# A change to a kernel

A Trainium2 kernel in Tile for eight cores. Each change is traced through the code before it is run; then its result is given, and at the end why.

## The inputs

From the reference program:

~~~python
D_MODEL = 2048
BATCH = 1
SEQ = 512
DEPTH = 1
PLE_DIM = 256
RMS_EPS = 1e-6
N_HEADS = 16
QK_NOPE_DIM = 128
QK_ROPE_DIM = 64
V_HEAD_DIM = 128
QK_HEAD_DIM = QK_NOPE_DIM + QK_ROPE_DIM
Q_LORA_RANK = 768
KV_LORA_RANK = 512
ROPE_THETA = 10000.0
Q_BLOCK = 128
D_RNN = D_MODEL
RNN_BLOCKS = 16
RNN_BLOCK_DIM = D_RNN // RNN_BLOCKS
CONV_WIDTH = 4
LRU_C = 8.0
PEER_HEADS = 8
N_KEYS = 128
N_EXPERTS = N_KEYS * N_KEYS
PEER_QUERY_DIM = 256
PEER_HALF = PEER_QUERY_DIM // 2
PEER_TOPK = 16
PEER_CHUNK = 128
IN_SPLITS = (Q_LORA_RANK, KV_LORA_RANK, QK_ROPE_DIM, D_RNN, D_RNN, D_MODEL, D_MODEL)
IN_WIDTH = Q_LORA_RANK + KV_LORA_RANK + QK_ROPE_DIM + 2 * D_RNN + 2 * D_MODEL
kernel_name = 'hybrid_mla_rglru_peer_block'
~~~

The reference program's inputs, by name, type and shape, before any split over the cores:

~~~text
x: bfloat16 [1, 512, 2048]
p: bfloat16 [1, 1, 512, 256]
attn_norm: bfloat16 [1, 2048]
w_in: bfloat16 [1, 2048, 9536]
b_gate: bfloat16 [1, 4096]
q_norm: bfloat16 [1, 768]
w_uq: bfloat16 [1, 768, 3072]
kv_norm: bfloat16 [1, 512]
w_ukv: bfloat16 [1, 512, 4096]
w_attn_o: bfloat16 [1, 2048, 2048]
conv_w: bfloat16 [1, 4, 2048]
conv_b: bfloat16 [1, 2048]
w_rg_a: bfloat16 [1, 16, 128, 128]
b_rg_a: bfloat16 [1, 16, 128]
w_rg_x: bfloat16 [1, 16, 128, 128]
b_rg_x: bfloat16 [1, 16, 128]
lru_lambda: bfloat16 [1, 2048]
w_rnn_o: bfloat16 [1, 2048, 2048]
w_out: bfloat16 [1, 2048, 2048]
ffn_norm: bfloat16 [1, 2048]
w_peer_q: bfloat16 [1, 2048, 2048]
peer_subkeys: bfloat16 [1, 8, 2, 128, 128]
peer_u: bfloat16 [1, 16384, 2048]
peer_v: bfloat16 [1, 16384, 2048]
ple_norm: bfloat16 [1, 2048]
w_ple_gate: bfloat16 [1, 2048, 2048]
w_ple_proj: bfloat16 [1, 256, 2048]
final_norm: bfloat16 [2048]
~~~

## The kernel

This version passes the check below. Parts that the changes do not touch are left out, as marked.

~~~python
import numpy as np
import ml_dtypes
from contextlib import ExitStack
from concourse import bass, mybir
from concourse.kernels.custom_comms.mesh import (
    tile_mesh_allgather_device,
    tile_mesh_alltoall_device,
)
from concourse.libnrt import PhysicalAddress, get_dma_mask_from_physical, logical_to_physical_core_id
AX = ("core_a", "core_b", "hbm")
def input_shard_spec():
    return {
        "w_uq": (None, None, AX),
        "w_ukv": (None, None, AX),
        "q_norm": (None, AX),
        "kv_norm": (None, AX),
        "w_attn_o": (None, None, AX),
        "conv_w": (None, None, AX),
        "conv_b": (None, AX),
        "w_rg_a": (None, AX, None, None),
        "b_rg_a": (None, AX, None),
        "w_rg_x": (None, AX, None, None),
# ... lines 23 to 31 left out
def _tables():
    f32, f16, b16 = np.float32, np.float16, ml_dtypes.bfloat16
    p = np.arange(128)
    half = 32
    inv = 1.0 / (10000.0 ** (np.arange(half, dtype=f32) / half))
    ang = inv[p % half][:, None].astype(f32) * np.arange(512, dtype=f32)[None, :]
    cos = np.cos(ang).astype(f32)
    sin = np.sin(ang).astype(f32)
# ... lines 40 to 47 left out
    c16 = np.concatenate([np.eye(128, dtype=f32), pd, pr, np.full((128, 128), 1 / 16.0, f32), np.tile(p.astype(f32), (128, 1))], 1).astype(f16)
# ... lines 49 to 52 left out
    c32 = np.concatenate([blk, np.tile(np.arange(16, dtype=f32), (128, 1))], 1).astype(f32)
    io = (np.arange(8)[:, None, None] * 16 + np.arange(16)[None, None, :] + np.zeros((1, 128, 1))).astype(f32)
    return cs, c16, cb, c32, io
def kernel(tc, ins, outs):
    nc = tc.nc
    B16, F16, F32, U32 = mybir.dt.bfloat16, mybir.dt.float16, mybir.dt.float32, mybir.dt.uint32
    ALU = mybir.AluOpType
    ACT = mybir.ActivationFunctionType
    AXL = mybir.AxisListType
    G = [list(range(8))]
    out = outs[0]
    ds = bass.ds
    V, S, P_, T = nc.vector, nc.scalar, nc.gpsimd, nc.tensor
# ... lines 66 to 78 left out
    def bank(shape=None, dt=F32, name="b"):
        return ps.tile(shape or [128, 512], dt, tag="b", name=name)
    cnt = [0]
    def evac(o, i, scale=None):
        cnt[0] += 1
        if cnt[0] % 2:
            if scale is None:
                V.tensor_copy(o, i)
            else:
                V.tensor_scalar(out=o, in0=i, scalar1=scale, scalar2=None, op0=ALU.mult)
        else:
            if scale is None:
                S.copy(o, i)
            else:
                S.activation(o, i, ACT.Copy, scale=scale)
    SP, PE = mybir.EngineType.SP, mybir.EngineType.PE
    ms = ExitStack()
    ms.enter_context(tc.manual_schedule(engines={SP, PE}))
    c16 = con.tile([128, 640], F16, name="c16")
    cb = con.tile([128, 512], B16, name="cb")
    gn = con.tile([16, 128], B16, name="gn")
    sync.dma_start(out=cb[:, 0:128], in_=d_cb[:, 0:128])
    sync.dma_start(out=gn[:], in_=ins["attn_norm"][0].rearrange("(k p) -> k p", p=128))
    wrm = con.tile([128, 512], B16, name="wrm")
# ... lines 103 to 107 left out
    for t in range(4):
        x_ = big.tile([128, 2048], B16, tag=f"s{12 + t}", name=f"x{t}")
# ... lines 110 to 113 left out
    pid = nc.sync.partition_id()
    c32 = con.tile([128, 144], F32, name="c32")
    io = con.tile([128, 16], F32, name="io")
    gl = con.tile([8, 3, 256], B16, name="gl")
    S.preload_act_table_set("exp_and_others")
    id16, pd16, pr16, inv32, iota128 = (c16[:, i * 128:(i + 1) * 128] for i in range(5))
    idb, maskb, oneb, selb = (cb[:, i * 128:(i + 1) * 128] for i in range(4))
    blk, iota16 = c32[:, 0:128], c32[:, 128:144]
    hown = con.tile([128, 4, 256], F32, name="hown")
    xp = con.tile([128, 16, 64], F16, name="xp")
    prjT = con.tile([128, 16, 64], F16, name="prjT")
    one1p = con.tile([128, 1], F32, name="one1p")
    P_.memset(one1p[:], 1.0)
    mhalf = con.tile([128, 4], F32, name="mhalf")
    P_.memset(mhalf[:], -0.5)
    def rsqrt_small(dst, src, n):
        S.activation(dst, src, ACT.Ln)
        S.activation(dst, dst, ACT.Exp, scale=-0.5)
# ... lines 132 to 139 left out
    gb3 = con.tile([128, 3, 256], B16, name="gb3")
    def gains():
        for i in range(3):
            pb = bank([128, 256])
            T.matmul(pb[:], lhsT=selb[0:8, :], rhs=gl[:, i, :], start=True, stop=True)
            S.copy(gb3[:, i, :], pb[:])
    def own_stats(pool, ts, pin=lambda i: i):
        n = len(ts)
        ss = pool.tile([128, 4], F32, name="ssn", bufs=2)
        for t in ts:
            jk = pool.tile([128, 256], F16, name="jk", bufs=2)
            pin(S.activation(jk[:], hown[:, t, :], ACT.Square, accum_out=ss[:, t - ts[0]:t - ts[0] + 1]))
        pb = bank([128, 4])
        T.matmul(pb[:, 0:n], lhsT=blk, rhs=ss[:, 0:n], start=True, stop=True)
        rs = pool.tile([128, 4], F32, name="rsn", bufs=2)
        pin(V.tensor_scalar(out=rs[:, 0:n], in0=pb[:, 0:n], scalar1=1e-6, scalar2=None, op0=ALU.add))
        P_.tensor_tensor(out=rs[:, 0:n], in0=rs[:, 0:n], in1=mhalf[:, 0:n], op=ALU.pow)
        return rs
    def own_scale(pool, ts, rs, gi, dt=F16, name="xn", pin=lambda i: i):
        xn = pool.tile([128, len(ts), 256], dt, name=name, tag=f"{name}{len(ts)}")
        for i, t in enumerate(ts):
            pin(V.scalar_tensor_tensor(out=xn[:, i, :], in0=hown[:, t, :], scalar=rs[:, i:i + 1], in1=gb3[:, gi, :], op0=ALU.mult, op1=ALU.mult))
        return xn
    def own_T(xn, ts, dst, pin=lambda i: i):
        n = len(ts)
        pt = bank([128, 2, n, 128], F16)
        for h in range(2):
            for i in range(n):
                T.transpose(pt[:, h, i, :], xn[:, i, h * 128:(h + 1) * 128], id16)
        dv = dst.rearrange("p (b h) j -> p h b j", h=2)
        for h in range(2):
            pin((S.copy if h else V.tensor_copy)(dv[:, h, :, ts[0] * 16:(ts[0] + n) * 16].rearrange("p b j -> p j b"), pt[:, h].rearrange("p t (a b) -> p (t a) b", b=8)))
    def nat(ap):
        return ap.rearrange("p (r t a) -> p t r a", r=8, t=4)
    def nat_out(ap):
        return ap.rearrange("p (t r a) -> p t r a", r=8, t=4)
    uT = []
    uS = []
    def u_load(n):
        for e in range(len(uS), len(uS) + n):
            us = big.tile([128, 2048], B16, tag=f"s{e}", name=f"ut{e}")
            sync.dma_start(out=us[:], in_=ins["peer_u"][0, e * 128:(e + 1) * 128, :])
            uS.append(us)
    def u_tiles(n, pin=lambda i: i, act=False):
        for e in range(len(uT), len(uT) + n):
            us = uS[e]
            for h in range(2):
                pt = bank([128, 8, 128], B16)
                for k in range(8):
                    T.transpose(pt[:, k, :], us[:, (h * 8 + k) * 128:(h * 8 + k + 1) * 128], idb)
                pin((S.copy if h or act else V.tensor_copy)(us[:, h * 1024:(h + 1) * 1024], pt[:].rearrange("p k f -> p (k f)")))
            uT.append(us[:].rearrange("p (k f) -> p k f", k=16))
    win = ins["w_in"]
    wc = Bp.tile([128, 16, 224], B16, name="wc")
# ... lines 194 to 196 left out
    gqb = Bp.tile([96, 1], B16, name="gqb")
    sync.dma_start(out=gqb[:], in_=ins["q_norm"][0, :].rearrange("(p o) -> p o", o=1))
    gkb = Bp.tile([64, 1], B16, name="gkb")
    sync.dma_start(out=gkb[:], in_=ins["kv_norm"][0, :].rearrange("(p o) -> p o", o=1))
    wis = {}
    def win_load(gi, off):
        wi = Ap.tile([128, 16, 256], B16, name="wi", bufs=2)
        sync.dma_start(out=wi[:], in_=win[0, :, ds(pid * 256 + off, 256)].rearrange("(k p) f -> p k f", p=128))
        wis[gi] = wi
    win_load(0, 1344)
    nT = Ap.tile([128, 16, 512], F16, name="nT")
    gT = Up.tile([128, 16], F32, name="gT")
    kp = tc.keep_in_program_order
    sas = []
    dgs = []
    def x_square(t):
        sa = Up.tile([128, 1], F32, name="sa", bufs=4)
        sb_ = Up.tile([128, 1], F32, name="sb_", bufs=4)
        j1 = big.tile([128, 2048], B16, tag="s10", name="j1")
        j2 = big.tile([128, 2048], B16, tag="s11", name="j2")
        kp(S.activation(j1[:, 0:1536], xs[t][:, 0:1536], ACT.Square, accum_out=sa[:]))
        kp(V.scalar_tensor_tensor(out=j2[:, 0:512], in0=xs[t][:, 1536:2048], scalar=1.0, in1=xs[t][:, 1536:2048], op0=ALU.mult, op1=ALU.mult, accum_out=sb_[:]))
        sas.append((sa, sb_))
    def x_rms(t):
        sa, sb_ = sas[t]
        kp(V.tensor_tensor(out=sa[:], in0=sa[:], in1=sb_[:], op=ALU.add))
        kp(V.tensor_scalar(out=sa[:], in0=sa[:], scalar1=1.0 / 2048, scalar2=1e-6, op0=ALU.mult, op1=ALU.add))
        P_.tensor_tensor(out=sa[:], in0=sa[:], in1=mhalf[:, 0:1], op=ALU.pow)
    def x_diag(t):
        dg = Up.tile([128, 128], F16, name="dg", bufs=4)
        kp(V.tensor_scalar(out=dg[:], in0=id16, scalar1=sas[t][0][:], scalar2=None, op0=ALU.mult))
        dgs.append(dg)
    def x_T(t, kqs):
        for kq in kqs:
            pb = bank([128, 4, 128])
            for k in range(4):
                T.matmul(pb[:, k, :], lhsT=xs[t][:, (kq * 4 + k) * 128:(kq * 4 + k + 1) * 128], rhs=dgs[t][:], start=True, stop=True)
            if kq == 1 or (t, kq) == (3, 3):
                for k in range(4):
                    kp(S.activation(nT[:, kq * 4 + k, t * 128:(t + 1) * 128], pb[:, k, :], ACT.Copy, scale=gT[:, kq * 4 + k:kq * 4 + k + 1]))
            else:
                eng = V
                kp(eng.tensor_tensor(out=nT[:, kq * 4:kq * 4 + 4, t * 128:(t + 1) * 128], in0=pb[:],
                                   in1=gT[:, kq * 4:kq * 4 + 4].unsqueeze(2).to_broadcast([128, 4, 128]), op=ALU.mult))
# ... lines 241 to 243 left out
    pk = bank()
    def s1(pb, c0, c1, half):
        hs = slice(half * 256, half * 256 + 256)
        for k in range(16):
            T.matmul(pb[:, hs], lhsT=wc[:, k, c0:c1], rhs=nT[:, k, hs], start=(k == 0), stop=(k == 15))
# ... lines 249 to 271 left out
    cwb = Up.tile([128, 2, 4], B16, name="cwb")
    for j in range(4):
        sync.dma_start(out=cwb[:, :, j], in_=ins["conv_w"][0, j, :].rearrange("(m p) -> p m", p=128))
    vb = Up.tile([128, 8], B16, name="vb")
# ... lines 276 to 279 left out
    wra = Up.tile([128, 2, 128], B16, name="wra")
    sync.dma_start(out=wra[:], in_=ins["w_rg_a"][0].rearrange("m p f -> p m f"))
    wrx = Up.tile([128, 2, 128], B16, name="wrx")
    sync.dma_start(out=wrx[:], in_=ins["w_rg_x"][0].rearrange("m p f -> p m f"))
    cw = Up.tile([128, 2, 4], F32, name="cw")
    V.tensor_copy(cw[:], cwb[:])
    vf = Up.tile([128, 8], F32, name="vf")
    V.tensor_copy(vf[:], vb[:])
    hb = Up.tile([128, 4], F32, name="hb")
    V.tensor_scalar(out=hb[:], in0=vf[:, 2:6], scalar1=0.5, scalar2=None, op0=ALU.mult)
    lam = vf[:, 6:8]
    ab = Up.tile([128, 2], F32, name="ab")
    S.activation(ab[:], lam, ACT.Abs)
    S.activation(ab[:], ab[:], ACT.Exp, scale=-1.0)
    lp = Up.tile([128, 2], F32, name="lp")
    V.tensor_scalar(out=lp[:], in0=ab[:], scalar1=1.0, scalar2=None, op0=ALU.add)
    S.activation(lp[:], lp[:], ACT.Ln)
    rl = Up.tile([128, 2], F32, name="rl")
    V.tensor_scalar(out=rl[:], in0=lam, scalar1=-1.0, scalar2=0.0, op0=ALU.mult, op1=ALU.max)
    sp4 = Up.tile([128, 2], F32, name="sp4")
    V.tensor_tensor(out=sp4[:], in0=rl[:], in1=lp[:], op=ALU.add)
    nsp4 = Up.tile([128, 2], F32, name="nsp4")
    V.tensor_scalar(out=nsp4[:], in0=sp4[:], scalar1=-4.0, scalar2=None, op0=ALU.mult)
    V.tensor_scalar(out=sp4[:], in0=sp4[:], scalar1=4.0, scalar2=None, op0=ALU.mult)
# ... lines 304 to 309 left out
    cst = Bp.tile([128, 1024], F16, name="cst")
    sync.dma_start(out=cst[:], in_=d_cs[:, :])
    cosT, sinT = cst[:, 0:512], cst[:, 512:1024]
    gq = Bp.tile([96, 1], F32, name="gq")
    V.tensor_copy(gq[:], gqb[:])
    gk = Bp.tile([64, 1], F32, name="gk")
    V.tensor_copy(gk[:], gkb[:])
    payq = Bp.tile([96, 512], F16, name="payq")
    payk = Bp.tile([64, 512], F16, name="payk")
    pays = Bp.tile([16, 1024], F16, name="pays")
    glq = Bp.tile([128, 6, 512], F16, name="glq")
    glk = Bp.tile([128, 4, 512], F16, name="glk")
    gls = Bp.tile([128, 1024], F16, name="gls")
    V.tensor_scalar(out=payq[:], in0=pq[:], scalar1=gq[:], scalar2=None, op0=ALU.mult)
    tile_mesh_allgather_device(tc, glq[:], payq[:], "R (i j) f -> S (R i) j f", sizes={"j": 6}, replica_groups=G)
    sqq = Bp.tile([96, 512], B16, name="sqq")
    S.activation(sqq[:], pq[:], ACT.Square)
    sqk = Bp.tile([64, 512], B16, name="sqk")
    S.activation(sqk[:], pk[0:64, :], ACT.Square)
    V.tensor_scalar(out=payk[:], in0=pk[0:64, :], scalar1=gk[:], scalar2=None, op0=ALU.mult)
    tile_mesh_allgather_device(tc, glk[:], payk[:], "R (i j) f -> S (R i) j f", sizes={"j": 4}, replica_groups=G)
    krs = Bp.tile([128, 512], F16, name="krs")
    S.copy(krs[64:128, :], pk[64:128, :])
    wuq = Bp.tile([128, 6, 640], B16, name="wuq")
    sync.dma_start(out=wuq[:, :, 0:384], in_=ins["w_uq"][0].rearrange("(p r) f -> p r f", r=6))
    wukv = Bp.tile([128, 4, 512], B16, name="wukv")
    sync.dma_start(out=wukv[:], in_=ins["w_ukv"][0].rearrange("(p r) f -> p r f", r=4))
    for d_, s_, w_ in ((384, 160, 32), (416, 128, 32), (448, 352, 32), (480, 320, 32), (512, 128, 64), (576, 320, 64)):
        P_.tensor_copy(wuq[:, :, d_:d_ + w_], wuq[:, :, s_:s_ + w_])
    bgb = Up.tile([128, 4], B16, name="bgb")
    bgt = ins["b_gate"][0].rearrange("(g c p) -> c p g", g=2, p=128)
    sync.dma_start(out=bgb[:, 0:2], in_=ins["b_gate"][0, ds(pid * 256, 256)].rearrange("(m p) -> p m", p=128))
    sync.dma_start(out=bgb[:, 2:4], in_=ins["b_gate"][0, ds(pid * 256 + 2048, 256)].rearrange("(m p) -> p m", p=128))
    bgh = Up.tile([128, 4], F32, name="bgh")
    V.tensor_scalar(out=bgh[:], in0=bgb[:], scalar1=0.5, scalar2=None, op0=ALU.mult)
    xr = Cp.tile([128, 2, 516], F16, name="xr")
    V.memset(xr[:, :, 0:4], 0.0)
    gy = Cp.tile([128, 2, 512], F16, name="gy")
    tha = Cp.tile([128, 2, 512], F16, name="tha")
    thr = Cp.tile([128, 2, 512], F16, name="thr")
    def win_chain(gi, m, half, st):
        if half == 0:
            st[gi, m] = bank()
        pb = st[gi, m]
        for k in range(half * 8, half * 8 + 8):
            T.matmul(pb[:], lhsT=wis[gi][:, k, m * 128:(m + 1) * 128], rhs=nT[:, k, :], start=(k == 0), stop=(k == 15))
        if half == 0:
            return
        if gi == 0:
            V.tensor_copy(xr[:, m, 4:516], pb[:])
        elif gi == 1:
            kp(S.activation(gy[:, m, :], pb[:], ACT.Gelu_apprx_tanh))
        else:
            dst = tha if gi == 2 else thr
            S.activation(dst[:, m, :], pb[:], ACT.Tanh, bias=bgh[:, (gi - 2) * 2 + m:(gi - 2) * 2 + m + 1], scale=0.5)
    wst = {}
    win_load(2, 5440)
    win_load(3, 7488)
    xo = Up.tile([128, 4, 256], B16, name="xo")
    for t in range(4):
        sync.dma_start(out=xo[:, t, :], in_=ins["x"][0, ds(pid * 16 + t * 128, 16), :].rearrange("a (b c) -> (a b) c", c=256))
    P_.tensor_copy(hown[:], xo[:])
    sync.dma_start(out=io[:], in_=d_io[ds(pid, 1), :, :].rearrange("o p f -> (o p) f"))
    u_load(4)
    wpq = Qp.tile([128, 16, 256], B16, name="wpq", tag="wq")
    sync.dma_start(out=wpq[:], in_=ins["w_peer_q"][0].rearrange("(k p) f -> p k f", p=128))
    win_chain(0, 0, 0, wst)
    psq = bank([16, 512])
    T.matmul(psq[:], lhsT=oneb[0:96, 0:16], rhs=sqq[:], start=True, stop=True)
    V.tensor_scalar(out=pays[:, 0:512], in0=psq[:], scalar1=1.0 / 768, scalar2=None, op0=ALU.mult)
    psk = bank([16, 512])
    T.matmul(psk[:], lhsT=oneb[0:64, 0:16], rhs=sqk[:], start=True, stop=True)
    V.tensor_scalar(out=pays[:, 512:1024], in0=psk[:], scalar1=1.0 / 512, scalar2=None, op0=ALU.mult)
    tile_mesh_allgather_device(tc, gls[:], pays[:], "R k f -> S (R k) f", replica_groups=G)
    win_chain(0, 0, 1, wst)
    for gi, m in ((0, 1), (1, 0)):
        for half in range(2):
            win_chain(gi, m, half, wst)
    prq = bank()
    prk = bank()
    T.matmul(prq[:], lhsT=inv32, rhs=gls[:, 0:512], start=True, stop=True)
    T.matmul(prk[:], lhsT=inv32, rhs=gls[:, 512:1024], start=True, stop=True)
    rq = Bp.tile([128, 512], F32, name="rq")
    rk = Bp.tile([128, 512], F32, name="rk")
    V.tensor_scalar(out=rq[:], in0=prq[:], scalar1=1e-6, scalar2=None, op0=ALU.add)
    V.tensor_scalar(out=rk[:], in0=prk[:], scalar1=1e-6, scalar2=None, op0=ALU.add)
    kp(S.preload_act_table_set("natural_log_exp_and_others"))
    kp(S.activation(rq[:], rq[:], ACT.Ln))
    kp(S.activation(rk[:], rk[:], ACT.Ln))
    kp(S.activation(rq[:], rq[:], ACT.Exp, scale=-0.5))
    kp(S.activation(rk[:], rk[:], ACT.Exp, scale=-0.5))
    for half in range(2):
        win_chain(1, 1, half, wst)
    ypay = Up.tile([128, 2, 512], F16, name="ypay")
    tiny = con.tile([128, 1], F32, name="tiny")
    V.memset(tiny[:], 1e-18)
    rt = {}
    for m in range(2):
        xc, xc16, th, ti, tt_, dn = (big.tile([128, 2048] if n_ == "xc16" else [128, 1024], F16 if n_ == "xc16" else F32, tag=f"s{4 + m * 6 + i_}", name=f"{n_}{m}")[:, 0:512] for i_, n_ in enumerate(("xc", "xc16", "th", "ti", "tt", "dn")))
        aa = th
        rt[m] = (xc, ti, aa, tt_, dn)
        V.tensor_scalar(out=xc[:], in0=xr[:, m, 4:516], scalar1=cw[:, m, 3:4], scalar2=vf[:, m:m + 1], op0=ALU.mult, op1=ALU.add)
        for j in (2, 1, 0):
            V.scalar_tensor_tensor(out=xc[:], in0=xr[:, m, 1 + j:513 + j], scalar=cw[:, m, j:j + 1], in1=xc[:], op0=ALU.mult, op1=ALU.add)
        V.tensor_copy(xc16[:], xc[:])
        pa = bank()
        T.matmul(pa[:], lhsT=wra[:, m, :], rhs=xc16[:], start=True, stop=True)
        tc.keep_in_program_order(S.activation(th[:], pa[:], ACT.Tanh, bias=hb[:, m:m + 1], scale=0.5))
        px = bank()
        T.matmul(px[:], lhsT=wrx[:, m, :], rhs=xc16[:], start=True, stop=True)
        tc.keep_in_program_order(S.activation(ti[:], px[:], ACT.Tanh, bias=hb[:, 2 + m:3 + m], scale=0.5))
        tc.keep_in_program_order(S.activation(tt_[:], th[:], ACT.Tanh, bias=sp4[:, m:m + 1], scale=sp4[:, m:m + 1]))
# ... lines 422 to 427 left out
    def rg_tail(m):
        xc, ti, aa, tt_, dn = rt[m]
        V.tensor_tensor(out=tt_[:], in0=tt_[:], in1=dn[:], op=ALU.subtract)
        S.activation(tt_[:], tt_[:], ACT.Exp, scale=0.5)
        V.memset(tt_[:, 0:1], 1.0)
        V.scalar_tensor_tensor(out=ti[:], in0=ti[:], scalar=1.0, in1=xc[:], op0=ALU.add, op1=ALU.mult)
        V.scalar_tensor_tensor(out=tt_[:], in0=tt_[:], scalar=0.5, in1=ti[:], op0=ALU.mult, op1=ALU.mult)
        V.tensor_tensor_scan(out=dn[:], data0=aa[:], data1=tt_[:], initial=0.0, op0=ALU.mult, op1=ALU.add)
        V.tensor_tensor(out=ypay[:, m, :], in0=dn[:], in1=gy[:, m, :], op=ALU.mult)
    kp(S.preload_act_table_set("exp_and_others"))
    qn = Cp.tile([128, 2, 512], F16, name="qn")
    qcols = (0, 192)
    for h in range(2):
        pb = bank()
        for r in range(6):
            T.matmul(pb[:], lhsT=wuq[:, r, qcols[h]:qcols[h] + 128], rhs=glq[:, r, :], start=(r == 0), stop=(r == 5))
        V.tensor_tensor(out=qn[:, h, :], in0=pb[:], in1=rq[:], op=ALU.mult)
# ... lines 445 to 450 left out
    t1 = Bp.tile([128, 512], F32, name="t1")
    t2 = Bp.tile([128, 512], F32, name="t2")
    V.tensor_tensor(out=t1[:], in0=pe[:], in1=cosT, op=ALU.mult)
    V.tensor_tensor(out=t2[:], in0=pr[:], in1=sinT, op=ALU.mult)
    V.tensor_tensor(out=t1[:], in0=t1[:], in1=t2[:], op=ALU.add)
    qpe = Cp.tile([128, 512], F16, name="qpe")
    V.tensor_tensor(out=qpe[:], in0=t1[:], in1=rq[:], op=ALU.mult)
    pkd = bank()
    T.matmul(pkd[:], lhsT=pd16[64:128, :], rhs=krs[64:128, :], start=True, stop=True)
    pkr = bank()
    T.matmul(pkr[:], lhsT=pr16[64:128, :], rhs=krs[64:128, :], start=True, stop=True)
    t1 = Bp.tile([128, 512], F32, name="t1")
    t2 = Bp.tile([128, 512], F32, name="t2")
    V.tensor_tensor(out=t1[:], in0=pkd[:], in1=cosT, op=ALU.mult)
    V.tensor_tensor(out=t2[:], in0=pkr[:], in1=sinT, op=ALU.mult)
    kpe = Cp.tile([128, 512], F16, name="kpe")
    V.tensor_tensor(out=kpe[:], in0=t1[:], in1=t2[:], op=ALU.add)
    kn = Cp.tile([128, 2, 512], F16, name="kn")
    for h in range(2):
        pb = bank()
        for r in range(4):
            T.matmul(pb[:], lhsT=wukv[:, r, h * 256:h * 256 + 128], rhs=glk[:, r, :], start=(r == 0), stop=(r == 3))
        V.tensor_tensor(out=kn[:, h, :], in0=pb[:], in1=rk[:], op=ALU.mult)
    rkT = Bp.tile([128, 4], F32, name="rkT")
    prt = bank([128, 4])
    one1 = con.tile([1, 1], F32, name="one1")
    V.memset(one1[:], 1.0)
    for t in range(4):
        T.matmul(prt[:, t:t + 1], lhsT=rk[0:1, t * 128:(t + 1) * 128], rhs=one1[:], start=True, stop=True)
    V.tensor_copy(rkT[:], prt[:])
    vt = Cp.tile([128, 4, 256], F16, name="vt")
    wv = wukv[:].rearrange("p r (h c) -> p r h c", h=2)[:, :, :, 128:256]
    for t in range(4):
        pb = bank([128, 256])
        for r in range(4):
            T.matmul(pb[:], lhsT=glk[:, r, t * 128:(t + 1) * 128], rhs=wv[:, r], start=(r == 0), stop=(r == 3))
        V.tensor_scalar(out=vt[:, t, :], in0=pb[:], scalar1=rkT[:, t:t + 1], scalar2=None, op0=ALU.mult)
# ... lines 488 to 492 left out
    yg = Ep.tile([128, 8, 1024], F16, name="yg", tag="yg")
    wro = Ep.tile([128, 16, 256], B16, name="wro", tag="wro")
    sync.dma_start(out=wro[:], in_=ins["w_rnn_o"][0].rearrange("(k p) f -> p k f", p=128))
    u_load(8)
    SC = 192.0 ** -0.5
    opay = Dp.tile([128, 2, 512], F16, name="opay")
    PTs = [Dp.tile([128, 4, 512], F16, name=f"PT{h}") for h in range(2)]
    def att_a(h, i):
# ... lines 501 to 505 left out
        mx = Dp.tile([128, 1], F32, name="mx", bufs=3)
        V.reduce_max(out=mx[:], in_=sps[:, 0:n], axis=AXL.X)
        nm = Dp.tile([128, 1], F32, name="nm", bufs=3)
        V.tensor_scalar(out=nm[:], in0=mx[:], scalar1=-SC, scalar2=None, op0=ALU.mult)
        pr_ = Dp.tile([128, 512], F16, name="pr_", bufs=3)
        l = Dp.tile([128, 1], F32, name="l", bufs=3)
        S.activation(pr_[:, 0:n], sps[:, 0:n], ACT.Exp, bias=nm[:], scale=SC, accum_out=l[:])
        li = Dp.tile([128, 1], F32, name="li", bufs=3)
        V.reciprocal(li[:], l[:])
        pn = Dp.tile([128, 512], F16, name="pn", bufs=3)
        V.tensor_scalar(out=pn[:, 0:n], in0=pr_[:, 0:n], scalar1=li[:], scalar2=None, op0=ALU.mult)
        return pn
    def att_b(h, i, pn):
        ptp = bank([128, 4, 128], F16)
        for j in range(i + 1):
            T.transpose(ptp[:, j, :], pn[:, j * 128:(j + 1) * 128], id16)
        evac(PTs[h][:, 0:i + 1, i * 128:(i + 1) * 128], ptp[:, 0:i + 1, :])
    def att_pv(h):
        po = bank()
        for j in range(4):
            T.matmul(po[:, j * 128:512], lhsT=vt[:, j, h * 128:(h + 1) * 128], rhs=PTs[h][:, j, j * 128:512], start=(j == 0), stop=(j == 3))
        evac(opay[:, h, :], po[:])
    gains()
    fillers = [lambda gi=gi, m=m, half=half: win_chain(gi, m, half, wst) for gi in (2, 3) for m in range(2) for half in range(2)]
    fillers += [lambda: u_tiles(1)] * 2
    steps = [(h, i) for h in range(2) for i in range(4)]
    pend = None
    for h, i in steps:
# ... lines 534 to 541 left out
        if (h, i) == (0, 3):
            tile_mesh_allgather_device(tc, yg[:], ypay[:].rearrange("p h t -> p (h t)"), "R p f -> S p R f", replica_groups=G)
        if (h, i) == (1, 1):
            att_pv(0)
# ... lines 546 to 551 left out
    og = Ep.tile([128, 8, 1024], F16, name="og")
    tile_mesh_allgather_device(tc, og[:], opay[:].rearrange("p h t -> p (h t)"), "R p f -> S p R f", replica_groups=G)
    Dst.close()
    ast.close()
# ... lines 556 to 558 left out
    wao = Fp.tile([128, 16, 256], B16, name="wao")
    sync.dma_start(out=wao[:], in_=ins["w_attn_o"][0].rearrange("(k p) f -> p k f", p=128))
    wo = Ep.tile([128, 2, 2048], B16, name="wo", tag="wro")
    sync.dma_start(out=wo[:], in_=ins["w_out"][0].rearrange("(k p) f -> p k f", p=128))
    u_load(4)
    z = Fp.tile([128, 2, 512], F16, name="z")
# ... lines 565 to 567 left out
    for src, w, th_, nm_ in ((ygv, wro, thr, "zb"), (ogv, wao, tha, "za")):
        for m in range(2):
            zz = Fp.tile([128, 512], F32, name=nm_, bufs=2)
            pb = bank()
            for k in range(16):
                T.matmul(pb[:], lhsT=w[:, k, m * 128:(m + 1) * 128], rhs=src[:, k // 2, k % 2, :], start=(k == 0), stop=(k == 15))
            V.scalar_tensor_tensor(out=zz[:], in0=th_[:, m, :], scalar=1.0, in1=pb[:], op0=ALU.add, op1=ALU.mult)
            zt[nm_, m] = zz
    for m in range(2):
        V.tensor_tensor(out=z[:, m, :], in0=zt["za", m][:], in1=zt["zb", m][:], op=ALU.add)
    def exchange(pool, part, rb):
        rc = pool.tile([128, 8, 256], F16, name="rc", bufs=rb)
        tile_mesh_alltoall_device(tc, rc[:], part[:], "R (S a) (b c) -> S (a b) R c", sizes={"c": 256}, replica_groups=G)
        return rc
    def reduce_add(pool, rc, t, pin=lambda i: i, eng=None, nb=1):
        s1 = pool.tile([128, 4, 256], F16, name="s1", bufs=1)
        pin(V.tensor_tensor(out=s1[:], in0=rc[:, 0:4, :], in1=rc[:, 4:8, :], op=ALU.add))
        s2 = pool.tile([128, 2, 256], F16, name="s2", bufs=nb)
        pin(V.tensor_tensor(out=s2[:], in0=s1[:, 0:2, :], in1=s1[:, 2:4, :], op=ALU.add))
        s3 = pool.tile([128, 256], F32, name="s3", bufs=nb)
        if eng is None:
            eng = V
        else:
            pin = lambda i: i
        pin(eng.tensor_tensor(out=s3[:], in0=s2[:, 0, :], in1=s2[:, 1, :], op=ALU.add))
        pin(eng.tensor_tensor(out=hown[:, t, :], in0=hown[:, t, :], in1=s3[:], op=ALU.add))
    parts = Ep.tile([128, 4, 2048], F16, name="parts", tag="yg")
    rcs = []
    for t in range(4):
        part = parts[:, t, :]
        for n in range(4):
            pb = bank()
            for m in range(2):
                T.matmul(pb[:], lhsT=z[:, m, t * 128:(t + 1) * 128], rhs=wo[:, m, n * 512:(n + 1) * 512], start=(m == 0), stop=(m == 1))
            if n % 2:
                kp(S.activation(part[:, n * 512:(n + 1) * 512], pb[:], ACT.Copy, scale=0.5))
            else:
                kp(V.tensor_scalar(out=part[:, n * 512:(n + 1) * 512], in0=pb[:], scalar1=0.5, scalar2=None, op0=ALU.mult))
        rcs.append(exchange(Dp, part, 4))
    ss = Dp.tile([128, 4], F32, name="ss4")
    def square(t):
        jk = Dp.tile([128, 256], F16, name="jk", bufs=2)
        kp(S.activation(jk[:], hown[:, t, :], ACT.Square, accum_out=ss[:, t:t + 1]))
    def stats(ts):
        n = len(ts)
        pb = bank([128, 4])
        T.matmul(pb[:, 0:n], lhsT=blk, rhs=ss[:, ts[0]:ts[0] + n], start=True, stop=True)
        rs = Dp.tile([128, 4], F32, name="rsn", bufs=2)
        kp(V.tensor_scalar(out=rs[:, 0:n], in0=pb[:, 0:n], scalar1=1e-6, scalar2=None, op0=ALU.add))
        P_.tensor_tensor(out=rs[:, 0:n], in0=rs[:, 0:n], in1=mhalf[:, 0:n], op=ALU.pow)
        return rs
    def pe_add(t):
        pb = bank([128, 256])
        for r in range(8):
            T.matmul(pb[:], lhsT=id16, rhs=rcs[t][:, r, :], start=(r == 0), stop=(r == 7))
        kp(V.tensor_tensor(out=hown[:, t, :], in0=hown[:, t, :], in1=pb[:], op=ALU.add))
        square(t)
    ta, tb = range(3), range(3, 4)
# ... lines 626 to 634 left out
    u_tiles(1, kp)
    xna = own_scale(Dp, ta, rsa, 0, pin=kp)
    xnb = own_scale(Dp, tb, rsb, 0, pin=kp)
    own_T(xna, ta, xp[:], kp)
    own_T(xnb, tb, xp[:], kp)
    u_tiles(16 - len(uT))
    Dst.close()
    Est.close()
    cst_.close()
    L = es.enter_context(tc.sbuf_pool(name="L", bufs=1, reuse_waits="tile"))
    L1st = ExitStack()
    L1 = L1st.enter_context(tc.sbuf_pool(name="L1", bufs=1, reuse_waits="tile"))
    Gp = L1st.enter_context(tc.sbuf_pool(name="Gp", bufs=1, reuse_waits="tile"))
    Kst = ExitStack()
    X = Kst.enter_context(tc.sbuf_pool(name="X", bufs=1, reuse_waits="tile"))
    xnT = X.tile([128, 8, 16, 64], F16, name="xnT")
    tile_mesh_allgather_device(tc, xnT[:].rearrange("p r k j -> p r (k j)"), xp[:].rearrange("p k j -> p (k j)"), "R p f -> S p R f", replica_groups=G)
    acts = [L1.tile([128, 16, 128], F16, name=f"act{q}", tag=f"act{q}") for q in range(4)]
    tg = L1.tile([128, 3, 512], F16, name="tg")
    i1r = L1.tile([128, 512], F16, name="i1r")
    i2r = L1.tile([128, 512, 4], F16, name="i2r")
    K = Kst.enter_context(tc.sbuf_pool(name="K", bufs=1, reuse_waits="tile"))
    sk = K.tile([128, 2, 128], B16, name="sk")
    sync.dma_start(out=sk[:], in_=ins["peer_subkeys"][0, 0].rearrange("c n d -> n c d"))
    skT = K.tile([128, 2, 128], B16, name="skT")
    pt = bank([128, 2, 128], B16)
    for c in range(2):
        T.transpose(pt[:, c, :], sk[:, c, :], idb)
    V.tensor_copy(skT[:], pt[:])
    pp = K.tile([64, 256], B16, name="pp")
    for t in range(4):
        sync.dma_start(out=pp[t * 16:(t + 1) * 16, :], in_=ins["p"][0, 0, ds(pid * 16 + t * 128, 16), :])
    wpp = Qp.tile([128, 2, 2048], B16, name="wpp", tag="wq")
    sync.dma_start(out=wpp[:], in_=ins["w_ple_proj"][0].rearrange("(k p) f -> p k f", p=128))
    vL = L1.tile([128, 6, 2048], B16, name="vL", tag="vL")
    vts = [vL[:, e, :] for e in range(6)]
    for e in range(6):
        sync.dma_start(out=vts[e], in_=ins["peer_v"][0, e * 128:(e + 1) * 128, :])
    qT = K.tile([128, 2, 512], F16, name="qT")
    scr1 = Gp.tile([128, 2048], F32, name="scr1", tag="oh", bufs=2)
    scr2 = Gp.tile([128, 2048], F32, name="scr2", tag="oh", bufs=2)
    for c in range(2):
        pb = bank()
        for k in range(16):
            T.matmul(pb[:], lhsT=wpq[:, k, c * 128:(c + 1) * 128], rhs=xnT[:, :, k, :], start=(k == 0), stop=(k == 15))
        V.tensor_copy(nat_out(qT[:, c, :]), nat(pb[:]))
    sc = scr1[:, 0:1024].rearrange("p (c t n) -> p c t n", c=2, t=4)
    for c in range(2):
        pb = bank([128, 4, 128])
        for t in range(4):
            T.matmul(pb[:, t, :], lhsT=qT[:, c, t * 128:(t + 1) * 128], rhs=skT[:, c, :], start=True, stop=True)
        S.copy(sc[:, c], pb[:])
    def phase1(e, each=lambda: None):
        pb = bank()
        for k in range(16):
            T.matmul(pb[:], lhsT=uT[e][:, k, :], rhs=xnT[:, :, k, :], start=(k == 0), stop=(k == 15))
            each()
        for q in range(4):
            S.activation(acts[q][:, e, :].rearrange("p (r a) -> p r a", a=16), nat(pb[:])[:, q], ACT.Gelu_apprx_tanh)
    tv = K.tile([128, 2, 4, 16], F32, name="tv")
    tix = K.tile([128, 2, 4, 16], U32, name="tix")
    NEG = -3.0e38
    for t in range(4):
        for c in range(2):
            s2 = scr2[:, 128 * (t % 2):128 * (t % 2) + 128]
            V.max(out=tv[:, c, t, 0:8], in_=sc[:, c, t, :])
            V.max_index(out=tix[:, c, t, 0:8], in_max=tv[:, c, t, 0:8], in_values=sc[:, c, t, :])
            V.match_replace(out=s2[:], in_to_replace=tv[:, c, t, 0:8], in_values=sc[:, c, t, :], imm_value=NEG)
            V.max(out=tv[:, c, t, 8:16], in_=s2[:])
            V.max_index(out=tix[:, c, t, 8:16], in_max=tv[:, c, t, 8:16], in_values=s2[:])
# ... lines 705 to 707 left out
    for t in range(4):
        V.tensor_tensor(out=cand[:, t], in0=tv[:, 0, t, :].unsqueeze(2).to_broadcast([128, 16, 16]),
                        in1=tv[:, 1, t, :].unsqueeze(1).to_broadcast([128, 16, 16]), op=ALU.add)
    bv = K.tile([128, 4, 16], F32, name="bv")
    bx = K.tile([128, 4, 16], U32, name="bx")
# ... lines 713 to 715 left out
        V.max(out=bv[:, t, 0:8], in_=cf)
        V.max_index(out=bx[:, t, 0:8], in_max=bv[:, t, 0:8], in_values=cf)
        V.match_replace(out=s2[:], in_to_replace=bv[:, t, 0:8], in_values=cf, imm_value=NEG)
        V.max(out=bv[:, t, 8:16], in_=s2[:])
        V.max_index(out=bx[:, t, 8:16], in_max=bv[:, t, 8:16], in_values=s2[:])
    kk = K.tile([128, 2, 64], U32, name="kk")
    bxf = bx[:].rearrange("p t k -> p (t k)")
    V.tensor_scalar(out=kk[:, 0, :], in0=bxf, scalar1=4, scalar2=None, op0=ALU.logical_shift_right)
    V.tensor_scalar(out=kk[:, 1, :], in0=bxf, scalar1=15, scalar2=None, op0=ALU.bitwise_and)
# ... lines 725 to 734 left out
    tk = K.tile([128, 3, 64], F16, name="tk")
    V.tensor_copy(tk[:, 0:2, :], isel[:].rearrange("p c t k -> p c (t k)"))
    ge = K.tile([128, 4, 16], F32, name="ge")
    V.tensor_tensor(out=ge[:], in0=bv[:], in1=bv[:, :, 0:1].to_broadcast([128, 4, 16]), op=ALU.subtract)
    S.activation(ge[:], ge[:], ACT.Exp)
    gs = K.tile([128, 4], F32, name="gs")
    V.reduce_sum(out=gs[:], in_=ge[:], axis=AXL.X)
    V.reciprocal(gs[:], gs[:])
    V.tensor_tensor(out=tk[:, 2, :].rearrange("p (t k) -> p t k", t=4), in0=ge[:], in1=gs[:].unsqueeze(2).to_broadcast([128, 4, 16]), op=ALU.mult)
    for e in range(2):
        phase1(e)
    ppT = K.tile([128, 2, 64], B16, name="ppT")
    pt = bank([128, 2, 64], B16)
    for c in range(2):
        T.transpose(pt[:, c, :], pp[:, c * 128:(c + 1) * 128], idb[0:64, 0:64])
    S.copy(ppT[:], pt[:])
    for mh in range(2):
        pb = bank([128, 8, 64])
        for m in range(8):
            for c in range(2):
                T.matmul(pb[:, m, :], lhsT=wpp[:, c, (mh * 8 + m) * 128:(mh * 8 + m + 1) * 128], rhs=ppT[:, c, :], start=(c == 0), stop=(c == 1))
        S.activation(prjT[:, mh * 8:mh * 8 + 8, :], pb[:], ACT.Copy, scale=0.5)
    for e in range(2, 8):
        phase1(e)
    tp = K.tile([16, 3, 512], F16, name="tp")
    for kd in range(3):
        pt = bank([16, 512], F16)
        for t in range(4):
            T.transpose(pt[:, t * 128:(t + 1) * 128], tk[:, kd, t * 16:(t + 1) * 16], id16)
        evac(tp[:, kd, :], pt[:])
    tile_mesh_allgather_device(tc, tg[:].rearrange("p k t -> p (k t)"), tp[:].rearrange("p k t -> p (k t)"), "R k f -> S (R k) f", replica_groups=G)
    V.tensor_scalar(out=i1r[:], in0=tg[:, 0, :], scalar1=io[:, 0:1], scalar2=None, op0=ALU.subtract)
    for q in range(4):
        V.tensor_copy(i2r[:, q * 128:(q + 1) * 128, :], tg[:, 1, q * 128:(q + 1) * 128].unsqueeze(2).to_broadcast([128, 128, 4]))
    def gate_gen(q):
        qsl = slice(q * 128, (q + 1) * 128)
        g1 = Gp.tile([128, 16, 128], F16, name="g1", bufs=2)
        for j in range(16):
            V.tensor_scalar(out=g1[:, j, :], in0=i1r[:, qsl], scalar1=float(j), scalar2=None, op0=ALU.is_equal)
        V.tensor_tensor(out=g1[:], in0=g1[:], in1=tg[:, 2, qsl].unsqueeze(1).to_broadcast([128, 16, 128]), op=ALU.mult)
        late = []
        for g in range(4):
            oh = Gp.tile([128, 32, 128], F16, name="oh", tag="oh", bufs=2)
            V.tensor_tensor(out=oh[:].rearrange("p t (a b) -> p t a b", b=4),
                            in0=i2r[:, q * 128 + g * 32:q * 128 + (g + 1) * 32, :].unsqueeze(2).to_broadcast([128, 32, 32, 4]),
                            in1=iota128.rearrange("p (a b) -> p a b", b=4).unsqueeze(1).to_broadcast([128, 32, 32, 4]), op=ALU.is_equal)
            pg = bank([128, 32, 16])
            for t in range(32):
                T.matmul(pg[:, t, :], lhsT=oh[:, t, :], rhs=g1[:, :, g * 32 + t], start=True, stop=True)
                if t < 31:
                    yield
            gsl = slice(g * 32, (g + 1) * 32)
            pgv = pg[:].rearrange("p t i -> p i t")
            if q == 0:
                V.tensor_tensor(out=acts[q][:, 0:12, gsl], in0=acts[q][:, 0:12, gsl], in1=pgv[:, 0:12], op=ALU.mult)
                late.append((gsl, pgv))
            else:
                V.tensor_tensor(out=acts[q][:, :, gsl], in0=acts[q][:, :, gsl], in1=pgv, op=ALU.mult)
            yield
        for gsl, pgv in late:
            V.tensor_tensor(out=acts[q][:, 12:16, gsl], in0=acts[q][:, 12:16, gsl], in1=pgv[:, 12:16], op=ALU.mult)
    for e in range(8, 12):
        phase1(e)
    for i in range(10):
        v_ = big.tile([128, 2048], B16, tag=f"s{i}", name=f"v{i + 6}")
        sync.dma_start(out=v_[:], in_=ins["peer_v"][0, (i + 6) * 128:(i + 7) * 128, :])
        vts.append(v_[:])
    gen0 = gate_gen(0)
    for e in range(12, 16):
        phase1(e, lambda: (next(gen0, None), next(gen0, None)))
    for _ in gen0:
        pass
    Kst.close()
    W = L1st.enter_context(tc.sbuf_pool(name="W", bufs=1, reuse_waits="tile"))
    wgs = []
    def wg_load(wg):
        k = len(wgs)
        sync.dma_start(out=wg, in_=ins["w_ple_gate"][0, k * 128:(k + 1) * 128, :])
        wgs.append(wg)
    for k in range(6):
        wg_load(big.tile([128, 2048], B16, tag=f"s{10 + k}", name=f"wg{k}")[:])
    wgq = Qp.tile([128, 2, 2048], B16, name="wgq", tag="wq")
    for k in range(2):
        wg_load(wgq[:, k, :])
    for k in range(8, 14):
        wg_load(W.tile([128, 2048], B16, name=f"wg{k}")[:])
    x2 = xp
    T0 = range(0, 3)
    oall = []
    for q in range(4):
        nxt = gate_gen(q + 1) if q < 3 else iter(())
        pb4 = [bank(name=f"b{n}") for n in range(4)]
        for e in range(16):
            for n in range(4):
                T.matmul(pb4[n][:], lhsT=acts[q][:, e, :], rhs=vts[e][:, n * 512:(n + 1) * 512], start=(e == 0), stop=(e == 15))
                for _ in range(3):
                    next(nxt, None)
            if q == 3 and e == 1:
                for j in range(2):
                    oall.append(Gp.tile([128, 8, 2, 256], B16, name=f"oall{j}", tag="oh", bufs=2))
                    P_.memset(oall[j][:], 0.0)
            if q == 3 and e == 9:
                rs0 = own_stats(L, T0)
            if q == 3 and e == 12:
                own_T(own_scale(L, T0, rs0, 1), T0, x2[:])
        if q < 2:
            wg_load(L1.tile([128, 2048], B16, name=f"wg{14 + q}", tag=f"act{q}")[:])
        part = L.tile([128, 2048], F16, name="part")
        for n in range(4):
            evac(part[:, n * 512:(n + 1) * 512], pb4[n][:])
        rc = exchange(L, part, 1)
        if q < 3:
            reduce_add(L, rc, q)
    def ple_mm(ts, mh, mid=None):
        n = len(ts) * 16
        c0 = ts[0] * 16
        pb = bank([128, 8, n])
        for m in range(8):
            if mid and m == 6:
                mid()
            for k in range(16):
                T.matmul(pb[:, m, :], lhsT=wgs[k][:, (mh * 8 + m) * 128:(mh * 8 + m + 1) * 128], rhs=x2[:, k, c0:c0 + n], start=(k == 0), stop=(k == 15))
        return pb
    def ple_post(ts, gp, mh, pb, pin):
        n = len(ts) * 16
        c0 = ts[0] * 16
        th = L.tile([128, 8, n], F32, name="thg", tag=f"thg{n}", bufs=2)
        pin(S.activation(th[:], pb[:], ACT.Tanh, scale=0.5))
        for h in range(2):
            pin(V.scalar_tensor_tensor(
                out=gp[:, h, 0:len(ts), :].rearrange("p t (a b) -> p b (t a)", b=8)[:, mh * 4:mh * 4 + 4],
                in0=th[:].rearrange("p (b h) j -> p h b j", h=2)[:, h], scalar=1.0,
                in1=prjT[:, mh * 8:mh * 8 + 8, c0:c0 + n].rearrange("p (b h) j -> p h b j", h=2)[:, h], op0=ALU.add, op1=ALU.mult))
    def ple_T(ts, gp, pin):
        n = len(ts)
        ptb = bank([128, n, 256], F16)
        for i in range(n):
            for h in range(2):
                T.transpose(ptb[:, i, h * 128:(h + 1) * 128], gp[:, h, i, :], id16)
        hs = hown[:, ts[0]:ts[0] + n, :]
        pin(V.tensor_tensor(out=hs, in0=hs, in1=ptb[:], op=ALU.add))
    def to_rank0(pairs):
        with tc.collective(replica_groups=G, shared_outs=[d for d, _ in pairs], sems=1, alternate_barrier_sems=True) as cc:
            (recv,) = cc.sems
            for arm in tc.SwitchCoreId([mybir.EngineType.Pool], n=128):
                r = arm.logical % 8
                phys = [logical_to_physical_core_id(arm.logical - r + i, arm.node_id_4) for i in range(8)]
                masks = [get_dma_mask_from_physical(p_, phys[0]) for p_ in phys]
                root = PhysicalAddress.from_phys(phys[0], node_id=arm.node_id_4)
                for dst, src in pairs:
                    cc.remote_dma(dst[:, r], src, remote_sem=recv, pid=root.pnc, routing_id=root.rid, dma_engine_mask=masks[r])
                if r == 0:
                    cc.wait_inc(recv, len(pairs) * sum(bin(m_).count("1") for m_ in masks), acquire=[d for d, _ in pairs])
    def ple_out(ts, rs, pin):
        n = len(ts)
        o16 = own_scale(L, ts, rs, 2, B16, "o16", pin)
        parts_ = []
        for j in sorted({t // 2 for t in ts}):
            tj = [t for t in ts if t // 2 == j]
            parts_.append((oall[j][:, :, tj[0] % 2:tj[-1] % 2 + 1, :], o16[:, tj[0] - ts[0]:tj[-1] + 1 - ts[0], :]))
        to_rank0(parts_)
        for t in ts:
            sync.dma_start(out=out[0, t * 128:(t + 1) * 128, :].rearrange("(r a) (b c) -> (a b) r c", a=16, c=256),
                           in_=oall[t // 2][:, :, t % 2, :])
    T1 = range(3, 4)
    gp0 = L.tile([128, 2, 3, 128], F16, name="gp0")
    gp1 = L.tile([128, 2, 1, 128], F16, name="gp1")
    g00 = ple_mm(T0, 0)
    g01 = ple_mm(T0, 1)
    reduce_add(L, rc, 3, kp)
    ple_post(T0, gp0, 0, g00, kp)
    rs1 = own_stats(L, T1, kp)
    xn1 = own_scale(L, T1, rs1, 1, pin=kp)
    ple_post(T0, gp0, 1, g01, kp)
    own_T(xn1, T1, x2[:], kp)
    ple_T(T0, gp0, kp)
    rs0 = []
    g10 = ple_mm(T1, 0, lambda: rs0.append(own_stats(L, T0, kp)))
    g11 = ple_mm(T1, 1)
    ple_out(T0, rs0[0], kp)
    ple_post(T1, gp1, 0, g10, kp)
    ple_post(T1, gp1, 1, g11, kp)
    ple_T(T1, gp1, kp)
    ple_out(T1, own_stats(L, T1, kp), kp)
    L1st.close()
    ms.close()
    es.close()
~~~

## The check

Each version is built for the chip and then run in the instruction-level simulator with its race detector on. The run must end, and the outputs must be finite and agree with the reference within bounds. A version can fail by a data race, a semaphore race, a deadlock, NaN or inf, wrong values, a read of memory that it has not written, or a refusal by the build. The simulator fills memory that was never written with NaN and refuses most reads of bytes that still belong to an earlier tile. Tile gives a tile its slot at its first write; tiles of one tag take their slots in the order in which the code first writes them, while other ready work may be reordered; a deadlock over slots is found when the kernel is built.

## Change 1, to the kernel above

~~~diff
--- before.py
+++ after.py
@@ -385,6 +385,7 @@
     for gi, m in ((0, 1), (1, 0)):
         for half in range(2):
             win_chain(gi, m, half, wst)
+    win_chain(1, 1, 0, wst)
     prq = bank()
     prk = bank()
     T.matmul(prq[:], lhsT=inv32, rhs=gls[:, 0:512], start=True, stop=True)
@@ -398,8 +399,7 @@
     kp(S.activation(rk[:], rk[:], ACT.Ln))
     kp(S.activation(rq[:], rq[:], ACT.Exp, scale=-0.5))
     kp(S.activation(rk[:], rk[:], ACT.Exp, scale=-0.5))
-    for half in range(2):
-        win_chain(1, 1, half, wst)
+    win_chain(1, 1, 1, wst)
     ypay = Up.tile([128, 2, 512], F16, name="ypay")
     tiny = con.tile([128, 1], F32, name="tiny")
     V.memset(tiny[:], 1e-18)
@@ -595,10 +595,11 @@
     rcs = []
     for t in range(4):
         part = parts[:, t, :]
+        pbs = [bank() for n in range(4)]
+        for m, n in [(m, n) for m in range(2) for n in range(4)] if t == 0 else [(m, n) for n in range(4) for m in range(2)]:
+            T.matmul(pbs[n][:], lhsT=z[:, m, t * 128:(t + 1) * 128], rhs=wo[:, m, n * 512:(n + 1) * 512], start=(m == 0), stop=(m == 1))
         for n in range(4):
-            pb = bank()
-            for m in range(2):
-                T.matmul(pb[:], lhsT=z[:, m, t * 128:(t + 1) * 128], rhs=wo[:, m, n * 512:(n + 1) * 512], start=(m == 0), stop=(m == 1))
+            pb = pbs[n]
             if n % 2:
                 kp(S.activation(part[:, n * 512:(n + 1) * 512], pb[:], ACT.Copy, scale=0.5))
             else:
@@ -679,11 +680,6 @@
             T.matmul(pb[:], lhsT=wpq[:, k, c * 128:(c + 1) * 128], rhs=xnT[:, :, k, :], start=(k == 0), stop=(k == 15))
         V.tensor_copy(nat_out(qT[:, c, :]), nat(pb[:]))
     sc = scr1[:, 0:1024].rearrange("p (c t n) -> p c t n", c=2, t=4)
-    for c in range(2):
-        pb = bank([128, 4, 128])
-        for t in range(4):
-            T.matmul(pb[:, t, :], lhsT=qT[:, c, t * 128:(t + 1) * 128], rhs=skT[:, c, :], start=True, stop=True)
-        S.copy(sc[:, c], pb[:])
     def phase1(e, each=lambda: None):
         pb = bank()
         for k in range(16):
@@ -691,6 +687,13 @@
             each()
         for q in range(4):
             S.activation(acts[q][:, e, :].rearrange("p (r a) -> p r a", a=16), nat(pb[:])[:, q], ACT.Gelu_apprx_tanh)
+    for c in range(2):
+        if c:
+            phase1(0)
+        pb = bank([128, 4, 128])
+        for t in range(4):
+            T.matmul(pb[:, t, :], lhsT=qT[:, c, t * 128:(t + 1) * 128], rhs=skT[:, c, :], start=True, stop=True)
+        S.copy(sc[:, c], pb[:])
     tv = K.tile([128, 2, 4, 16], F32, name="tv")
     tix = K.tile([128, 2, 4, 16], U32, name="tix")
     NEG = -3.0e38
@@ -741,8 +744,7 @@
     V.reduce_sum(out=gs[:], in_=ge[:], axis=AXL.X)
     V.reciprocal(gs[:], gs[:])
     V.tensor_tensor(out=tk[:, 2, :].rearrange("p (t k) -> p t k", t=4), in0=ge[:], in1=gs[:].unsqueeze(2).to_broadcast([128, 4, 16]), op=ALU.mult)
-    for e in range(2):
-        phase1(e)
+    phase1(1)
     ppT = K.tile([128, 2, 64], B16, name="ppT")
     pt = bank([128, 2, 64], B16)
     for c in range(2):
@@ -801,7 +803,7 @@
         vts.append(v_[:])
     gen0 = gate_gen(0)
     for e in range(12, 16):
-        phase1(e, lambda: (next(gen0, None), next(gen0, None)))
+        phase1(e, lambda: (next(gen0, None), next(gen0, None), next(gen0, None)))
     for _ in gen0:
         pass
     Kst.close()
@@ -824,34 +826,42 @@
     for q in range(4):
         nxt = gate_gen(q + 1) if q < 3 else iter(())
         pb4 = [bank(name=f"b{n}") for n in range(4)]
-        for e in range(16):
+        tail = 12 if q == 3 else 16
+        for e in range(tail):
             for n in range(4):
                 T.matmul(pb4[n][:], lhsT=acts[q][:, e, :], rhs=vts[e][:, n * 512:(n + 1) * 512], start=(e == 0), stop=(e == 15))
                 for _ in range(3):
                     next(nxt, None)
             if q == 3 and e == 1:
                 for j in range(2):
-                    oall.append(Gp.tile([128, 8, 2, 256], B16, name=f"oall{j}", tag="oh", bufs=2))
-                    P_.memset(oall[j][:], 0.0)
-            if q == 3 and e == 9:
+                    ob = Gp.tile([128, 2, 8, 256], B16, name=f"oall{j}", tag="oh", bufs=2)
+                    P_.memset(ob[:], 0.0)
+                    oall += [ob[:, 0], ob[:, 1]]
+            if q == 3 and e == 8:
                 rs0 = own_stats(L, T0)
-            if q == 3 and e == 12:
+            if q == 3 and e == 11:
                 own_T(own_scale(L, T0, rs0, 1), T0, x2[:])
         if q < 2:
             wg_load(L1.tile([128, 2048], B16, name=f"wg{14 + q}", tag=f"act{q}")[:])
         part = L.tile([128, 2048], F16, name="part")
         for n in range(4):
-            evac(part[:, n * 512:(n + 1) * 512], pb4[n][:])
+            for e in range(tail, 16):
+                T.matmul(pb4[n][:], lhsT=acts[q][:, e, :], rhs=vts[e][:, n * 512:(n + 1) * 512], start=False, stop=(e == 15))
+            if q == 3 and n == 3:
+                V.tensor_copy(part[:, 1536:1792], pb4[n][:, 0:256])
+                S.copy(part[:, 1792:2048], pb4[n][:, 256:512])
+            else:
+                evac(part[:, n * 512:(n + 1) * 512], pb4[n][:])
         rc = exchange(L, part, 1)
         if q < 3:
             reduce_add(L, rc, q)
-    def ple_mm(ts, mh, mid=None):
+    def ple_mm(ts, mh, mid={}):
         n = len(ts) * 16
         c0 = ts[0] * 16
         pb = bank([128, 8, n])
         for m in range(8):
-            if mid and m == 6:
-                mid()
+            if m in mid:
+                mid[m]()
             for k in range(16):
                 T.matmul(pb[:, m, :], lhsT=wgs[k][:, (mh * 8 + m) * 128:(mh * 8 + m + 1) * 128], rhs=x2[:, k, c0:c0 + n], start=(k == 0), stop=(k == 15))
         return pb
@@ -874,42 +884,43 @@
         hs = hown[:, ts[0]:ts[0] + n, :]
         pin(V.tensor_tensor(out=hs, in0=hs, in1=ptb[:], op=ALU.add))
     def to_rank0(pairs):
-        with tc.collective(replica_groups=G, shared_outs=[d for d, _ in pairs], sems=1, alternate_barrier_sems=True) as cc:
-            (recv,) = cc.sems
+        with tc.collective(replica_groups=G, shared_outs=[d for d, _ in pairs], sems=len(pairs), alternate_barrier_sems=True) as cc:
             for arm in tc.SwitchCoreId([mybir.EngineType.Pool], n=128):
                 r = arm.logical % 8
+                if r == 0:
+                    cc.wait_entry_barrier(synchronizes=[d for d, _ in pairs])
                 phys = [logical_to_physical_core_id(arm.logical - r + i, arm.node_id_4) for i in range(8)]
                 masks = [get_dma_mask_from_physical(p_, phys[0]) for p_ in phys]
                 root = PhysicalAddress.from_phys(phys[0], node_id=arm.node_id_4)
-                for dst, src in pairs:
-                    cc.remote_dma(dst[:, r], src, remote_sem=recv, pid=root.pnc, routing_id=root.rid, dma_engine_mask=masks[r])
-                if r == 0:
-                    cc.wait_inc(recv, len(pairs) * sum(bin(m_).count("1") for m_ in masks), acquire=[d for d, _ in pairs])
+                for recv, (dst, src) in zip(cc.sems, pairs):
+                    if r:
+                        cc.remote_dma(dst[:, r], src, remote_sem=recv, pid=root.pnc, routing_id=root.rid, dma_engine_mask=masks[r])
+                    else:
+                        cc.wait_inc(recv, sum(bin(m_).count("1") for m_ in masks[1:]), acquire=[dst])
     def ple_out(ts, rs, pin):
-        n = len(ts)
         o16 = own_scale(L, ts, rs, 2, B16, "o16", pin)
-        parts_ = []
-        for j in sorted({t // 2 for t in ts}):
-            tj = [t for t in ts if t // 2 == j]
-            parts_.append((oall[j][:, :, tj[0] % 2:tj[-1] % 2 + 1, :], o16[:, tj[0] - ts[0]:tj[-1] + 1 - ts[0], :]))
-        to_rank0(parts_)
+        for i, t in enumerate(ts):
+            pin(S.copy(oall[t][:, 0, :], o16[:, i, :]))
+        to_rank0([(oall[t][:], o16[:, i, :]) for i, t in enumerate(ts)])
         for t in ts:
-            sync.dma_start(out=out[0, t * 128:(t + 1) * 128, :].rearrange("(r a) (b c) -> (a b) r c", a=16, c=256),
-                           in_=oall[t // 2][:, :, t % 2, :])
+            sync.dma_start(out=out[0, t * 128:(t + 1) * 128, :].rearrange("(r a) (b c) -> (a b) r c", a=16, c=256), in_=oall[t][:])
     T1 = range(3, 4)
     gp0 = L.tile([128, 2, 3, 128], F16, name="gp0")
     gp1 = L.tile([128, 2, 1, 128], F16, name="gp1")
     g00 = ple_mm(T0, 0)
-    g01 = ple_mm(T0, 1)
-    reduce_add(L, rc, 3, kp)
+    pb = bank([128, 256])
+    for r in range(8):
+        T.matmul(pb[:], lhsT=id16, rhs=rc[:, r, :], start=(r == 0), stop=(r == 7))
+    kp(V.tensor_tensor(out=hown[:, 3, :], in0=hown[:, 3, :], in1=pb[:], op=ALU.add))
+    rs1 = []
+    g01 = ple_mm(T0, 1, {3: lambda: rs1.append(own_stats(L, T1, kp))})
     ple_post(T0, gp0, 0, g00, kp)
-    rs1 = own_stats(L, T1, kp)
-    xn1 = own_scale(L, T1, rs1, 1, pin=kp)
+    xn1 = own_scale(L, T1, rs1[0], 1, pin=kp)
+    own_T(xn1, T1, x2[:], kp)
     ple_post(T0, gp0, 1, g01, kp)
-    own_T(xn1, T1, x2[:], kp)
     ple_T(T0, gp0, kp)
     rs0 = []
-    g10 = ple_mm(T1, 0, lambda: rs0.append(own_stats(L, T0, kp)))
+    g10 = ple_mm(T1, 0, {6: lambda: rs0.append(own_stats(L, T0, kp))})
     g11 = ple_mm(T1, 1)
     ple_out(T0, rs0[0], kp)
     ple_post(T1, gp1, 0, g10, kp)
~~~

### Trace

1. The diff, in its order.
 - Hunks 1-2: `win_chain(1, 1, 0, wst)` moves ahead of `prq`/`prk`; half 1 stays after the Exp work. One PSUM bank is held longer.
 - Hunk 3: the z-by-wo product uses four banks `pbs`; for t == 0 the loop is m outer, n inner.
 - Hunks 4-5: the `sc` matmuls move below `def phase1`, with `phase1(0)` between c = 0 and c = 1.
 - Hunk 6: `phase1(1)` alone replaces the loop over e = 0, 1.
 - Hunk 7: the `each` callback for e = 12..15 now takes three `next(gen0, None)` instead of two.
 - Hunk 8: for q == 3 the last four e of the expert product run bank by bank; `oall` becomes four views of two `oh` tiles; the statistics move to e == 8 and 11; the last evacuation is split; `mid` becomes a dict.
 - Hunk 9: `to_rank0` has one semaphore per pair, an entry-barrier wait on rank 0, and a local copy for rank 0; the tail uses a PE sum instead of `reduce_add` for t = 3.

2. Hunks 1-2. Half 0 executes `st[gi, m] = bank()` and k = 0..7, with start at k = 0. Half 1 takes `pb = st[gi, m]` and k = 8..15, with stop at 15. Between them `prq` and `prk` use their own tiles. Could a start there clear the bits of the open group? The PSUM page of the Trainium skill says that `first_mm` clears the bank that holds the output; live full-bank tiles have distinct banks, so the open sum survives. Its data, `wis[1]` and `nT`, is already read by `win_chain(1, 0, ...)`.

3. Hunk 3. At t = 0 the order is (0,0),(0,1),(0,2),(0,3),(1,0)...(1,3). Each `pbs[n]` sees one m = 0 with start and one m = 1 with stop, in its own bank. First writes follow the order of the `bank()` calls. For t = 1..3 the order is n outer as before. The evacuation of n reads `pbs[n]`, whose matmuls stand earlier on PE and wait for none of these evacuations. Four banks are open within one trip, the same number as `pb4` later opens. Nothing circular appears.

4. Hunks 4-6. `phase1(0)` reads `uT[0]` and `xnT`, both complete before the `wpq` matmuls that stand above it. It writes `acts[0..3][:, 0, :]`. `scr1` is a separate tile, and c = 1 writes `sc[:, 1]` before the V.max loop that reads both c. Is any e lost? The calls are 0, then 1, then 2..7, 8..11, 12..15: every e once.

5. Hunk 7, the generator. In `gate_gen(0)` each g runs t = 0..31; `if t < 31: yield` gives 31 yields, and the `yield` after the `acts` multiply gives one more. That is 32 per g and 128 over four g. The code after them, `for gsl, pgv in late:`, runs on the 129th `next`.

6. Count under the old callback: 4 values of e times 16 k times 2 = 128 nexts. The generator stops at its 128th yield, and the late loop runs in `for _ in gen0: pass`, which stands after `phase1(15)`. All of `acts[0][:, 0:16, :]` has then been produced.

7. Count under the new callback: call c makes nexts 3c - 2 to 3c.
 - First call (e = 12, k = 0): nexts 1-3.
 - Call 32 (e = 13, k = 15): nexts 94-96, the end of g = 2.
 - Call 43: nexts 127, 128, 129. Calls 33-48 belong to e = 14, so call 43 is e = 14, k = 10.
 
 Next 128 performs the g = 3 multiply over `acts[0][:, 0:12, gsl]`; next 129 enters the late loop.

8. What has been emitted at that point? `phase1` runs the k loop with `each()` first, and only afterwards `S.activation(acts[q][:, e, :]..., ACT.Gelu_apprx_tanh)`. So `acts[0][:, 12, :]` and `acts[0][:, 13, :]` are written, while `[:, 14, :]` comes after k = 15 of this same trip and `[:, 15, :]` after the next trip.

9. The late instruction is `V.tensor_tensor(out=acts[q][:, 12:16, gsl], in0=acts[q][:, 12:16, gsl], in1=pgv[:, 12:16], op=ALU.mult)`. Its in0 covers rows 14 and 15 for all four gsl, 128 tokens. Does anything else write those rows first? The multiplies for g touch only `0:12`, and `phase1(0..13)` only rows 0..13. `acts` are tiles of L1, opened after the earlier pools closed, and carry no memset. The rows have no writer under this tile before the read.

10. Could Tile put the Gelu of e = 14 and 15 ahead of the multiply? Dependencies follow the traced order: the multiply reads and writes rows 12..15 first, so the later Gelu writes of rows 14 and 15 are ordered after it. Reordering of ready work cannot cross that. The read therefore meets bytes that were never written, or an earlier tile's bytes in the reused space, on every schedule. Even if it were tolerated, Gelu would then overwrite rows 14 and 15 with no gate applied, giving wrong values.

11. Hunk 8, the rest. For q = 3, e = 0..11 run across banks with start at e = 0, then e = 12..15 per bank with `start=False` and stop at 15; e = 15 is never met in the first loop. The split evacuation writes 1536:1792 and 1792:2048 from columns 0:256 and 256:512 of the bank: shapes agree. The two engines read one bank; the language's bank-level tracking serialises two engines on one bank. `own_T` at e == 11 writes `x2[:]` columns 0..47.

12. The `oall` views: `ob` is [128, 2, 8, 256], two per j, so `oall[0..3]` each [128, 8, 256]. `oall[t][:, 0, :]` is [128, 256], as is `o16[:, i, :]`. The output DMA's `(a b) r c` matches [128, 8, 256].

13. Hunk 9. Each pair has its semaphore; ranks 1..7 send, rank 0 expects the sum of the bit counts of `masks[1:]`, which matches the seven senders. Rank 0 fills slot 0 by `S.copy` before the collective. How `wait_entry_barrier` behaves is not shown. In the tail, the PE sum reads `rc`, `own_stats` at m = 3 of `g01` waits on the V add and the S square, both pinned ahead of `ple_post(g00)`; no cycle closes. `own_T` for T1 writes columns 48..63, apart from the 0..47 that `g01` reads.

14. Weighing. The barrier call and builder limits are uncertain and unseen. The certain fault is step 9: the third `next` drains `gen0` in e = 14, and its late multiply reads rows 14 and 15 of `acts[0]` ahead of their only writer. A NaN or a wrong value would be only the consequence of that read, so the forecast is a failure by reading memory not written under this tile.

Verdict before the run: it reads memory that it has not written, or goes out of bounds (chance of passing: 3 in 100).

### Result

The version read memory that it had not written, or went out of bounds.

~~~text
concourse.bass_interp.WorkerFailure: Worker process crashed during simulation: 1 (exit code 1), 2 (exit code 1), 3 (exit code 1), 4 (exit code 1), 5 (exit code 1), 6 (exit code 1), 7 (exit code 1), 8 (exit code 1)
Worker 1 raised RuntimeError: Attempt to read data for sbuf tensor act0_1673 (id: 205) accessed memory that's potentially conflicting with
- parts_1197 (line 594, id: 190)
(The other workers' errors are in this exception's `raised`, and on stderr.)
~~~

## Trying a fix

Step 9 found it, with the count of step 7: `act0_1673` (id 205) is `acts[0]`, whose rows 14 and 15 the late multiply reads unwritten. The bytes still belong to `parts_1197` (line 594, id 190), closed with its pool. The repair must keep next 129 behind `phase1(15)`; later gates have no late part.

~~~diff
--- before.py
+++ after.py
@@ -803,6 +803,7 @@
         vts.append(v_[:])
     gen0 = gate_gen(0)
+    early0 = zip(range(128), gen0)
     for e in range(12, 16):
-        phase1(e, lambda: (next(gen0, None), next(gen0, None), next(gen0, None)))
+        phase1(e, lambda: (next(early0, None), next(early0, None), next(early0, None)))
     for _ in gen0:
         pass
~~~

The callback still takes three steps, but `zip` asks `range(128)` first and leaves `gen0` at its 128th yield. The late loop runs in `for _ in gen0`, after all 16 Gelu rows. Four `pg` banks are held from e = 14 beside the rotating `phase1` bank, which eight banks would carry. The main remaining risk is the tail that never ran: the entry-barrier call, the per-pair semaphores and the local copy on rank 0. Chance of passing: 77 in 100.

The patched version passed the check.

The pass confirms that holding the late multiplies back behind `phase1(15)` is enough. The patch cures the fault and keeps three steps per k for all 128 yields, giving up only the late part inside the callbacks. Moving that loop out of `gate_gen`, behind the drain, gives the same traced order, but it was not run. Hunk 9 passed with the rest, not alone, and the patched version was not run on a chip. That eight banks carry the load rested on left-out lines.

## Why change 1 failed

A read has to stand behind its writer in the traced order, since Tile draws its dependencies from that order and adds no writer that comes later. Before the change the order rested on a count alone: two nexts in each of 64 callbacks use up exactly the 128 yields, so the late loop could run only in `for _ in gen0: pass`.

A chip would be harmed (not run): the code's traced order multiplies stale bytes, and the later Gelu overwrites rows 14 and 15 with ungated values.

The trace in hindsight. The forecast was right. Steps 7 to 9 decided it and hold. Step 10 left open "never written, or an earlier tile's bytes in the reused space"; the message settles the second. The message gives no range, so that rows 14 and 15 are the bytes meant rests on the trace and on the pass that followed. Step 13 left `wait_entry_barrier` open, as "not shown"; the patched version, with hunk 9's code unchanged, passes in the simulator, which settles that doubt for the check alone. The same holds for step 3's four open banks and step 11's split evacuation.

To carry over. When a callback advances a generator faster, count its yields against the calls, and check that the code after the last yield does not read rows that the interleaved loop has yet to write.
